# Residual transformer blocks: feed-forward, gated linear, cross, differential and selected attention

A Trainium2 kernel in Tile, and a series of changes to it. Each change is traced through the code, then its result is given.

The kernel runs a chain of residual blocks over 512 tokens of 1024 features; the residual lies in eight [128, 512] tiles `net.xt`, features on partitions and tokens on columns. Weights arrive by DMA in `wraw`, `split` divides them into a float32r high and low part on the scalar and vector engines, and `mm3` adds three matmul products in a PSUM bank. Norm scales over features on partitions come from `colsum`, which sums squares over the partitions with a matmul against `ones`, copies the result to SBUF and transposes it so that tokens lie on partitions. `Slots` hands out single-buffer slots and PSUM banks, taking the first allowed entry of `idle` and returning to its end. Generators are interleaved by `weave`, and semaphores derived from the tile accesses order the engines.

## The inputs

The reference program's inputs, by name, type and shape:

~~~text
x: float32 [1, 512, 1024]
mem: float32 [1, 256, 1024]
ffn1_norm: float32 [1, 1024]
ffn1_w_gate: float32 [1, 1024, 2816]
ffn1_w_up: float32 [1, 1024, 2816]
ffn1_w_down: float32 [1, 2816, 1024]
mix_norm: float32 [1, 1024]
w_in: float32 [1, 1024, 3104]
gate_fwd_w: float32 [1, 16, 256]
gate_fwd_b: float32 [1, 256]
gate_bwd_w: float32 [1, 16, 256]
gate_bwd_b: float32 [1, 256]
gla_norm: float32 [1, 512]
conv_w: float32 [1, 3, 512]
conv_b: float32 [1, 512]
w_out: float32 [1, 1024, 1024]
xattn_norm: float32 [1, 1024]
mem_norm: float32 [1, 1024]
xattn_w_q: float32 [1, 1024, 1024]
xattn_w_kv: float32 [1, 1024, 2048]
xattn_w_o: float32 [1, 1024, 1024]
ffn2_norm: float32 [1, 1024]
ffn2_w_gate: float32 [1, 1024, 2816]
ffn2_w_up: float32 [1, 1024, 2816]
ffn2_w_down: float32 [1, 2816, 1024]
final_norm: float32 [1024]
positions_2: int32 [1, 512]
norm_mix_2: float32 [2, 1024]
norm_mlp_2: float32 [2, 1024]
mlp_w1_2: float32 [2, 1024, 4096]
mlp_w2_2: float32 [2, 4096, 1024]
diff_w_in_2: float32 [1, 1024, 3072]
diff_q_norm_2: float32 [1, 64]
diff_k_norm_2: float32 [1, 64]
diff_lam_q1_2: float32 [1, 64]
diff_lam_k1_2: float32 [1, 64]
diff_lam_q2_2: float32 [1, 64]
diff_lam_k2_2: float32 [1, 64]
diff_subln_2: float32 [1, 128]
diff_w_out_2: float32 [1, 1024, 1024]
dsa_w_in_2: float32 [1, 1024, 2376]
dsa_cq_norm_2: float32 [1, 256]
dsa_w_uq_2: float32 [1, 256, 1024]
dsa_w_uq_idx_2: float32 [1, 256, 512]
dsa_q_norm_2: float32 [1, 64]
dsa_k_norm_2: float32 [1, 64]
dsa_w_out_2: float32 [1, 1024, 1024]
~~~

## The kernel

This version passes the check below. Parts that the changes do not touch are left out, as marked.

~~~python
from collections import deque
from contextlib import ExitStack
import numpy as np
import concourse.bass as bass
import concourse.tile as tile
from concourse import mybir
from concourse.masks import make_identity
F32 = mybir.dt.float32
F32R = mybir.dt.float32r
I32 = mybir.dt.int32
AF = mybir.ActivationFunctionType
ALU = mybir.AluOpType
AX = mybir.AxisListType
P = 128
T = 512
D = 1024
ND = 8
EPS = 1e-6
BIG = 1e30
FILL = -3.0e38
MARK = -3.4e38
THR = -3.2e38
VEC = {}
# ... lines 24 to 30 left out
NVEC = _off
def layout(i):
    f = {n: np.asarray(a) for n, a in i.items()}
    def fm(w):
        k, n = w.shape
        return np.ascontiguousarray(w.reshape(k // P, P, n // P, P).transpose(2, 1, 0, 3))
    def tm(w, width, kt=2):
        k, n = w.shape
        return np.ascontiguousarray(
            w.reshape(k // (kt * P), kt, P, n // width, width).transpose(3, 0, 2, 1, 4))
    def cols(v):
        return v.reshape(-1, P).T
    def act(x):
        n = x.shape[0]
        return np.ascontiguousarray(x.T.reshape(ND, P, n).transpose(1, 0, 2))
    lam = [f["diff_lam_q1_2"][0], f["diff_lam_k1_2"][0], f["diff_lam_q2_2"][0],
           f["diff_lam_k2_2"][0]]
    def spread(v):
        v = np.concatenate(v)
        return np.ascontiguousarray(np.broadcast_to(v[None], (P, v.shape[0])))
    def groups(a, b, n):
        return [np.concatenate([a[:, g * n:(g + 1) * n], b[:, g * n:(g + 1) * n]], 1)
                for g in range(a.shape[1] // n)]
    heads = ("diff_q_norm_2", "diff_k_norm_2", "dsa_q_norm_2", "dsa_k_norm_2")
    def tail(v):
        return np.concatenate([np.ones(16, v.dtype), v[16:]] * 2)
    def turned(q, k):
        a, b = f[q][0], f[k][0]
        own = [v[0:16] for v in (a, b) for _ in range(4)]
        other = [np.concatenate([v[8:16], v[0:8]]) for v in (a, b) for _ in range(4)]
        return spread(own + other)
# ... lines 62 to 79 left out
    return {
# ... lines 81 to 87 left out
        "sgain": turned("dsa_q_norm_2", "dsa_k_norm_2"),
        "gate": gate.reshape(33, 512),
        "tri": tri.astype(np.float32),
        "f1g": fm(f["ffn1_w_gate"][0]), "f1u": fm(f["ffn1_w_up"][0]), "f1d": fm(f["ffn1_w_down"][0]),
        "f2g": fm(f["ffn2_w_gate"][0]), "f2u": fm(f["ffn2_w_up"][0]), "f2d": fm(f["ffn2_w_down"][0]),
        "wq": fm(wi[:, 0:256]), "wk": fm(wi[:, 256:512]), "wv": tm(wi[:, 512:1024], 512),
        "wr": fm(wi[:, 1024:1536]),
        "wz": np.ascontiguousarray(wi[:, 1536:1568].reshape(8, P, 32).transpose(1, 0, 2)),
        "wbg": fm(wi[:, 1568:2080]), "wcg": fm(wi[:, 2080:2592]), "wxv": fm(wi[:, 2592:3104]),
        "wo": fm(f["w_out"][0]),
# ... lines 98 to 100 left out
        "m2a": fm(f["mlp_w1_2"][1]), "m2b": fm(f["mlp_w2_2"][1]),
        "dqk": np.concatenate([tm(w, 512) for w in groups(dw[:, 0:1024], dw[:, 1024:2048], 256)]),
        "dv": tm(dw[:, 2048:3072], 256, 4), "do": fm(f["diff_w_out_2"][0]),
        "skv": np.concatenate([tm(w, 512) for w in groups(sw[:, 256:1280], sw[:, 1280:2304], 256)]),
        "si": tm(np.concatenate([sw[:, 0:256], sw[:, 2304:2376]], axis=1), 328),
        "suq": tm(f["dsa_w_uq_2"][0], 256), "sui": tm(f["dsa_w_uq_idx_2"][0], 512),
        "so": fm(f["dsa_w_out_2"][0]),
    }
class Slots:
    def __init__(self, pool, shape, tag, n):
        self.pool, self.shape, self.tag = pool, shape, tag
        self.idle = deque(range(n))
        self.held = {}
    def take(self, dt, name, among=None):
        i = next((s for s in self.idle if among is None or s in among), None)
        if i is None:
            raise MemoryError(f"no {self.tag} for {name}: " + " ".join(sorted(t.name for _, t in self.held.values())))
        self.idle.remove(i)
        t = self.pool.tile(self.shape, dt, name=name, tag=f"{self.tag}{i}", bufs=1)
        if TRACE and self.tag == "g": print(name, len(self.idle))
        self.held[id(t)] = (i, t)
        return t
    def give(self, t):
        i, _ = self.held.pop(id(t))
        self.idle.append(i)
class Net:
    def __init__(self, ctx, tc, d):
# ... lines 128 to 130 left out
        pool = lambda n, **k: ctx.enter_context(tc.tile_pool(name=n, bufs=1, **k))
        self.cp = pool("const")
        self.xp = pool("resid")
        self.wp = pool("weights")
        self.sp = pool("small")
        self.slots = Slots(pool("slots"), [P, T], "g", NG)
        self.bigs = Slots(pool("bigs"), [P, 4, T], "b", NB)
        self.keeps = Slots(pool("keeps"), [P, 32], "k", NK)
        self.banks = Slots(pool("banks", space=bass.MemoryType.PSUM), [P, T], "p", 8)
        self.setA, self.setB = range(8), range(8)
        self.ahead = deque()
        self.silu = None
        self.cos = None
        self.xt = [self.xp.tile([P, T], F32, name=f"x{j}", tag=f"x{j}") for j in range(ND)]
        self.vec = self.cp.tile([P, NVEC], F32, name="vec")
        nc.scalar.dma_start(self.vec, d["vec"])
        nc.scalar.preload_act_table_set("silu_and_others")
        self.ident = self.cp.tile([P, P], F32, name="ident")
        make_identity(nc, self.ident)
        self.ones = self.cp.tile([P, 32], F32, name="ones")
        nc.vector.memset(self.ones, 1.0)
    def uid(self, n):
        self.count += 1
        return f"{n}_{self.count}"
    def g(self, n="g", dt=F32):
        return self.slots.take(dt, self.uid(n))
    def r(self, n="r"):
        return self.slots.take(F32R, self.uid(n))
    def pair(self, n="r"):
        return self.r(n + "h"), self.r(n + "l")
    def big(self, n="b", dt=F32R):
        return self.bigs.take(dt, self.uid(n))
    def keep(self, n="k"):
        return self.keeps.take(F32, self.uid(n))
    def acc(self, n="a"):
        return self.banks.take(F32, self.uid(n), self.setA)
    def aux(self, n="x"):
        return self.banks.take(F32, self.uid(n), self.setB)
    def free(self, *tiles):
        for t in tiles:
            if isinstance(t, (list, tuple)):
                self.free(*t)
                continue
            for s in (self.slots, self.bigs, self.keeps, self.banks):
                if id(t) in s.held:
                    s.give(t)
                    break
            else:
                raise KeyError("not a held buffer")
    def small(self, n="s"):
        self.count += 1
        return self.sp.tile([P, 32], F32, name=f"{n}_{self.count}", tag=f"s{self.count % NS}", bufs=1)
    def wide(self, n="w"):
        self.count += 1
        return self.sp.tile([P, 128], F32, name=f"{n}_{self.count}", tag=f"w{self.count % NWIDE}", bufs=1)
    def col(self, name, j=0):
        o, _ = VEC[name]
        return self.vec[:, o + j:o + j + 1]
    def load_set(self, name):
        with ExitStack() as c:
            if self.silu is not None:
                c.enter_context(self.tc.issue_after(self.silu.ins))
            return self.nc.scalar.preload_act_table_set(name).ins
    def split(self, src, hi, lo):
        self.nc.scalar.copy(hi, src)
        self.nc.vector.tensor_tensor(lo, src, hi.bitcast(F32), ALU.subtract)
    def fetch(self, ap):
        n = int(np.prod(ap.shape[1:]))
        names = "abcd"[:len(ap.shape) - 1]
        lay = f"p ({' '.join(names)}) -> p {' '.join(names)}"
        dims = dict(zip(names[1:], ap.shape[2:]))
        raw = self.wp.tile([P, 1024], F32, name=self.uid("wraw"), tag="wraw", bufs=NRAW)
        self.nc.sync.dma_start(raw[:, :n].rearrange(lay, **dims), ap)
        return raw, n, lay, dims
    def parts(self, chunk):
        raw, n, lay, dims = chunk
        hi = self.wp.tile([P, 1024], F32R, name=self.uid("whi"), tag="whi", bufs=NW)
        lo = self.wp.tile([P, 1024], F32R, name=self.uid("wlo"), tag="wlo", bufs=NW)
        self.split(raw[:, :n], hi[:, :n], lo[:, :n])
        return tuple(t[:, :n].rearrange(lay, **dims) for t in (hi, lo))
    def load(self, ap):
        if self.ahead:
            return self.ahead.popleft()
        return self.parts(self.fetch(ap))
    def mm3(self, out, lh, ll, rh, rl, start, stop):
        mm = self.nc.tensor.matmul
        mm(out, lh, rh, start=start, stop=False)
        mm(out, lh, rl, start=False, stop=False)
        mm(out, ll, rh, start=False, stop=stop)
    def dense(self, out, ap, X):
        nk = len(X)
        wh, wl = self.load(ap)
        for k, (xh, xl) in enumerate(X):
            self.mm3(out, wh[:, k, :], wl[:, k, :], xh, xl, k == 0, k == nk - 1)
    def dense_rows(self, outs, src, X):
        nc_, _, kt, w = src.shape
        nk = len(X)
        for c in range(nc_):
            wh, wl = self.load(src[c])
            for k2 in range(kt):
                k = kt * c + k2
                xh, xl = X[k]
                for tb, o in enumerate(outs):
                    s = slice(tb * P, (tb + 1) * P)
                    self.mm3(o, xh[:, s], xl[:, s], wh[:, k2, :], wl[:, k2, :],
                             k == 0, k == nk - 1)
            yield
    def rsqrt(self, a, n, out=None):
        nc = self.nc
        y = self.small("y") if out is None else out
        t = self.small("t")
        y, t, a = y[:, :n], t[:, :n], a[:, :n]
        nc.vector.tensor_scalar(y.bitcast(I32), a.bitcast(I32), 1, None, ALU.logical_shift_right)
        nc.vector.tensor_scalar(y.bitcast(I32), y.bitcast(I32), -1, 0x5F3759DF, ALU.mult, ALU.add)
        for _ in range(3):
            nc.vector.tensor_tensor(t, y, y, ALU.mult)
            nc.vector.scalar_tensor_tensor(t, t, -0.5, a, ALU.mult, ALU.mult)
            nc.vector.scalar_tensor_tensor(y, t, 1.5, y, ALU.add, ALU.mult)
        return y
    def meanvar(self, s, n, width):
        a = self.small("ms")
        self.nc.vector.tensor_scalar(a[:, :n], s, 1.0 / width, EPS, ALU.mult, ALU.add)
        return a
    def colsum(self, bank, sq, n=4):
        nc, m = self.nc, 32 * n
        row = self.wide("cs")
        for tb in range(n):
            r = slice(32 * tb, 32 * tb + 32)
            nc.tensor.matmul(bank[r, 0:P], self.ones, sq[:, tb * P:(tb + 1) * P],
                             start=True, stop=True)
        nc.scalar.copy(row[0:m, :], bank[0:m, 0:P])
        nc.tensor.transpose(bank[:, P:P + m], row[0:m, :], self.ident[0:m, 0:m])
        return bank[:, P:P + m].rearrange("p (b c) -> p b c", c=32)[:, :, 0]
    def rowcast(self, out, y, n=4):
        for tb in range(n):
            self.nc.tensor.transpose(out[:, tb * P:(tb + 1) * P],
                                     y[:, tb:tb + 1].to_broadcast([P, P]), self.ident)
    def row(self, y):
        rp, row = self.aux("rp"), self.g("row")
        self.rowcast(rp, y)
        self.nc.scalar.copy(row, rp)
        self.free(rp)
        return row
def weave(tc, main, fill, rate, lead=None):
    due = 0.0
    while True:
        if lead:
            with tc.high_priority(offset=int(lead)):
                if next(main, DONE) is DONE:
                    break
# ... lines 281 to 288 left out
def ahead(probe, turned, product, depth):
    due = deque()
    units = [(i, qb) for i in range(2) for qb in range(4)]
    for u in range(len(units) + depth):
        if u < len(units):
            due.append((*units[u], probe(*units[u])))
        if u >= depth:
            i, qb, e = due.popleft()
            turned(i, qb, e)
            if qb == 3:
                yield
                product(i)
        yield
def run(gen):
    for _ in gen:
        pass
def chain(*gens):
    for g in gens:
        yield from g
class Prep:
    def __init__(self, net, gain, gain2=None):
        self.net, self.gain, self.gain2 = net, gain, gain2
        self.X = [None] * ND
        self.acc = None
        self.acc2 = None
        if gain2 is not None:
            o, w = VEC[gain]
            o2, _ = VEC[gain2]
            self.gg = net.keep("gg")
            net.nc.vector.tensor_tensor(self.gg[:, :w], net.vec[:, o:o + w],
                                        net.vec[:, o2:o2 + w], ALU.mult)
    def add(self, j):
        self.operand(j)
        self.squares(j)
    def operand(self, j):
        net, nc = self.net, self.net.nc
        x = net.xt[j]
        gc = net.col(self.gain, j) if self.gain2 is None else self.gg[:, j:j + 1]
        hi, lo = net.pair("x")
        nc.scalar.activation(hi, x, AF.Copy, scale=gc)
        nc.vector.scalar_tensor_tensor(lo, x, gc, hi.bitcast(F32), ALU.mult, ALU.subtract)
        self.X[j] = (hi, lo)
    def squares(self, j):
        net, x = self.net, self.net.xt[j]
        self.acc = self.square(self.acc, x, None)
        if self.gain2 is not None:
            self.acc2 = self.square(self.acc2, x, net.col(self.gain, j))
    def square(self, acc, x, scale):
        net, nc = self.net, self.net.nc
        sq = net.g("sq")
        if scale is None:
            nc.scalar.activation(sq, x, AF.Square)
        else:
            nc.scalar.activation(sq, x, AF.Square, scale=scale)
        if acc is None:
            return sq
        nc.vector.tensor_tensor(acc, acc, sq, ALU.add)
        net.free(sq)
        return acc
    def done(self, want_row=True):
        net, nc = self.net, self.net.nc
        pt = net.aux("ss")
        ss = net.colsum(pt, self.acc)
        net.free(self.acc)
        if self.gain2 is not None:
            ss2 = net.colsum(pt[:, 256:512], self.acc2)
            net.free(self.acc2, self.gg)
        self.tok = net.keep("tok")
        y = net.rsqrt(net.meanvar(ss, 4, D), 4, self.tok)
        self.first = None
        if self.gain2 is not None:
            self.first = net.row(y)
            t, y2 = net.small("t2")[:, 0:4], net.small("y2")
            nc.vector.tensor_tensor(t, y, y, ALU.mult)
            nc.vector.tensor_tensor(t, ss2, t, ALU.mult)
            y2 = net.rsqrt(net.meanvar(t, 4, D), 4, y2)
            nc.vector.tensor_tensor(y, y2, y, ALU.mult)
        net.free(pt)
        self.row = net.row(y) if want_row else None
        return self
    def drop(self):
        self.net.free(self.X)
    def drop_scales(self):
        self.net.free(self.tok)
        if self.row is not None:
            self.net.free(self.row)
def pieces(n, m):
    k = -(-n // m)
    cut = [n * i // k for i in range(k + 1)]
    return list(zip(cut, cut[1:]))
def updown(net, prep, nf, hidden, down_src, scale, nxt, out=None):
    nc = net.nc
    prep.done()
    parts = pieces(nf, 8)
    net.setA = net.setB = range(8)
    def up(a, b, big):
        hid = []
        if big:
            tiles = [net.big("hb") for _ in range(4)]
        for n, f in enumerate(range(a, b)):
            if big:
                hi, lo = tiles[n // 4][:, n % 4, :], tiles[2 + n // 4][:, n % 4, :]
            else:
                hi, lo = net.pair("h")
            hidden(f, prep, hi, lo)
            hid.append((hi, lo))
        return hid, (tiles if big else hid)
    def down(a, b, hid, last):
        for j in range(ND):
            pd = net.acc("pd")
            net.dense(pd, down_src[j, :, a:b, :], hid[0])
            if scale is None:
                nc.vector.tensor_tensor(net.xt[j], pd, net.xt[j], ALU.add)
            else:
                nc.vector.scalar_tensor_tensor(net.xt[j], pd, scale, net.xt[j], ALU.mult, ALU.add)
            net.free(pd)
            if last:
                if nxt is not None:
                    nxt.add(j)
                if out is not None:
                    nc.sync.dma_start(out[:, j, :], net.xt[j])
        net.free(hid[1])
    pend = None
    for i, (a, b) in enumerate(parts):
        hid = up(a, b, i % 2 == 1)
        if i == len(parts) - 1:
            prep.drop()
        if pend is not None:
            down(*pend, False)
        pend = (a, b, hid)
    prep.drop_scales()
    down(*pend, True)
def ffn(net, prep, wg, wu, wd, nxt):
    nc, d = net.nc, net.d
    def hidden(f, prep, hi, lo):
        pg, pu = net.acc("pg"), net.acc("pu")
        net.dense(pg, d[wg][f], prep.X)
        net.dense(pu, d[wu][f], prep.X)
        t, u = net.g("t"), net.g("u")
        nc.vector.tensor_tensor(t, pg, prep.row, ALU.mult)
        net.silu = nc.scalar.activation(t, t, AF.Silu)
        nc.vector.tensor_tensor(u, pu, prep.row, ALU.mult)
        nc.vector.tensor_tensor(u, u, t, ALU.mult)
        net.split(u, hi, lo)
        net.free(pg, pu, t, u)
    updown(net, prep, 22, hidden, d[wd], 0.5, nxt)
def mlp(net, prep, w1, w2, nxt, out=None):
    nc, d = net.nc, net.d
    def hidden(f, prep, hi, lo):
        pu = net.acc("pu")
        net.dense(pu, d[w1][f], prep.X)
        t = net.g("t")
        nc.vector.tensor_tensor(t, pu, prep.row, ALU.mult)
        nc.vector.scalar_tensor_tensor(t, t, 0.0, t, ALU.max, ALU.mult)
        net.split(t, hi, lo)
        net.free(pu, t)
    updown(net, prep, 32, hidden, d[w2], None, nxt, out)
def project_out(net, src, X, ks, nxt):
    k0, k1 = ks
    nk = k1 - k0
    nj = max(1, ND // nk)
    for j in range(ND):
        if j % nj == 0:
            w = src[j:j + nj, :, k0:k1, :].rearrange("j p k c -> p j k c")
            wh, wl = net.load(w)
        pd = net.acc("pd")
        for k in range(nk):
            xh, xl = X[k0 + k]
            net.mm3(pd, wh[:, j % nj, k, :], wl[:, j % nj, k, :], xh, xl, k == 0, k == nk - 1)
        net.nc.vector.tensor_tensor(net.xt[j], pd, net.xt[j], ALU.add)
        net.free(pd)
        if nxt is not None:
            nxt.add(j)
        yield
    net.free(X[k0:k1])
def gla_head(net, h, L, tri, dup, V, O, oss):
    nc = net.nc
    mm = nc.tensor.matmul
    q, k = dup["wq", h], dup["wk", h]
    pb = net.aux("pb")
    for tb in range(4):
        s = slice(tb * P, (tb + 1) * P)
        mm(pb[0:64, s], L[tb][:, h * P:h * P + 64], tri[:, 0, :], start=True, stop=True)
        mm(pb[64:128, s], L[tb][:, h * P + 64:h * P + P], tri[:, 1, :], start=True, stop=True)
    bl, dec = net.small("bl"), net.small("dec")
    pbv = pb.rearrange("p (n c) -> p n c", c=64)
# ... lines 475 to 490 left out
    for p in range(4):
        s = slice(p * P, (p + 1) * P)
        mm(pa[0][:, s], kin[0:64, s], qin[0:64, s], start=True, stop=True)
        mm(pa[1][:, s], kin[64:128, s], qin[64:128, s], start=True, stop=True)
    net.free(kin)
    at, ab = net.g("at"), net.g("ab")
# ... lines 497 to 505 left out
    for tb in range(4):
        s = slice(tb * P, (tb + 1) * P)
        nc.tensor.transpose(pk[:, s], kst[:, s], net.ident)
    net.free(kst)
    nc.scalar.copy(kt, pk)
    net.free(pk)
    yield
    pd = [net.aux("pds") for _ in range(2)]
    for n in range(8):
        o = (n % 2) * 64
        mm(pd[n % 2][:, (n // 2) * P:(n // 2 + 1) * P],
           kt[o:o + 64, (n // 2) * P:(n // 2 + 1) * P],
           V[n // 2][o:o + 64, h * P:(h + 1) * P], start=True, stop=True)
    net.free(kt)
    S = [net.g("S") for _ in range(2)]
    st = lambda rows, n: S[n // 4][rows, (n % 4) * P:(n % 4 + 1) * P]
    nc.vector.memset(st(slice(0, 64), 0), 0.0)
    nc.vector.memset(st(slice(64, 128), 7), 0.0)
    for n in range(7):
        m = 7 - n
        for lo, a, b in ((0, n, n + 1), (64, m, m - 1)):
            r = slice(lo, lo + 64)
            nc.vector.scalar_tensor_tensor(st(r, b), st(r, a), dec[r, a:a + 1],
                                           pd[a % 2][r, (a // 2) * P:(a // 2 + 1) * P],
                                           ALU.mult, ALU.add)
    net.free(pd)
    yield
    po = net.aux("po")
    for p in range(4):
        s = slice(p * P, (p + 1) * P)
        mm(po[:, s], V[p][:, h * P:(h + 1) * P], at[:, s], start=True, stop=False)
        for n in (2 * p, 2 * p + 1):
            c = slice(n * 64, n * 64 + 64)
            mm(po[:, c], st(slice(0, P), n), qin[:, c], start=False, stop=n % 2 == 1)
    net.free(at, qin, S)
    o, sq = net.g("o"), net.g("osq")
    nc.scalar.copy(o, po)
    nc.scalar.activation(sq, po, AF.Square)
    net.free(po)
    pt = net.aux("pt")
    nc.vector.tensor_copy(oss[:, 4 * h:4 * h + 4], net.colsum(pt, sq))
    net.free(sq, pt)
    O.append(o)
    yield
def conv(net, X, R, C):
    nc, d = net.nc, net.d
    for i in range(4):
        u, y, t = net.g("cu"), net.g("cy"), net.g("ct")
        pc = net.acc("pc")
        net.dense(pc, d["wcg"][i], X)
        nc.vector.tensor_tensor(u, pc, R, ALU.mult)
        net.free(pc)
        yield
        px = net.acc("px")
        net.dense(px, d["wxv"][i], X)
        nc.vector.tensor_tensor(t, px, R, ALU.mult)
        nc.vector.tensor_tensor(u, t, u, ALU.mult)
# ... lines 563 to 569 left out
        pg = net.acc("pg")
        net.dense(pg, d["wbg"][i], X)
        nc.vector.tensor_tensor(t, pg, R, ALU.mult)
        nc.vector.tensor_tensor(y, y, t, ALU.mult)
# ... lines 574 to 578 left out
def out_gate(net, X, R, SR):
    nc, d = net.nc, net.d
    for i in range(4):
        pr = net.acc("pr")
        net.dense(pr, d["wr"][i], X)
        t, e = net.g("rt"), net.g("re")
        nc.vector.tensor_tensor(t, pr, R, ALU.mult)
# ... lines 586 to 592 left out
def mixing(net, prep, nxt, kv):
    nc, d = net.nc, net.d
    mm = nc.tensor.matmul
    prep.done()
    R, tok, X = prep.row, prep.tok, prep.X
    net.setA, net.setB = range(4), range(4, 8)
    gate, tri_ = net.g("gatew"), net.g("tri")
    nc.scalar.dma_start(gate[0:33, :], d["gate"])
    tri = tri_[:, 0:256].rearrange("p (a c) -> p a c", a=2)
    nc.scalar.dma_start(tri, d["tri"])
    pz, zt = net.acc("pz"), net.g("zt")
    net.dense(pz[0:32, :], d["wz"], X)
    nc.vector.tensor_tensor(zt[0:32, :], pz[0:32, :], R[0:32, :], ALU.mult)
    nc.vector.memset(zt[32:33, :], 1.0)
    net.free(pz)
    L = []
    pre = net.load_set("natural_log_exp_and_others")
    for tb in range(4):
        pl = net.aux("pl")
        mm(pl, zt[0:33, tb * P:(tb + 1) * P], gate[0:33, :], start=True, stop=True)
        t, l = net.g("t"), net.g("L")
        with net.tc.issue_after(pre):
            nc.scalar.activation(t, pl, AF.Abs)
        nc.scalar.activation(t, t, AF.Exp, scale=-1.0)
        nc.scalar.activation(t, t, AF.Ln, bias=1.0)
        nc.vector.scalar_tensor_tensor(l, pl, 0.0, t, ALU.min, ALU.subtract)
        net.free(pl, t)
        L.append(l)
    net.free(zt, gate)
    dup = {}
    for i in range(2):
        for w, sc in (("wq", 0.125), ("wk", 1.0)):
            pq = net.acc("pq")
            net.dense(pq, d[w][i], X)
            for s in range(2):
                t = net.g("dup")
# ... lines 629 to 636 left out
    V = []
    for tb in range(4):
        v = net.g("v")
        nc.scalar.activation(v, pv[tb], AF.Copy, scale=tok[:, tb:tb + 1])
        V.append(v)
    net.free(pv)
    O, C, SR = [], [], []
    oss = net.keep("oss")
    def rest():
        yield from conv(net, X, R, C)
        yield from out_gate(net, X, R, SR)
        prep.drop()
        prep.drop_scales()
        yield from kv.operand()
        yield from project_out(net, d["wo"], [None] * 4 + C, (4, 8), None)
        yield from kv.build()
    def heads():
        for h in range(4):
            yield from gla_head(net, h, L, tri, dup, V, O, oss)
        net.free(L, V, tri_)
        y = net.rsqrt(net.meanvar(oss[:, 0:16], 16, P), 16, oss)
        while len(SR) < 4:
            yield
        for h in range(4):
# ... lines 661 to 670 left out
            yield
        net.free(oss)
    A = []
    weave(net.tc, heads(), rest(), RATE['mix'], LEAD['mix'])
    net.setA = net.setB = range(8)
    run(project_out(net, d["wo"], A, (0, 4), nxt))
class MemKV:
    def __init__(self, net):
        self.net = net
        self.ready = False
    def operand(self):
        net, nc, d = self.net, self.net.nc, self.net.d
        M = 256
        self.m = [net.pair("m") for _ in range(4)]
        acc = net.g("msq")
        self.X = []
        for j in range(ND):
            raw = net.g("mraw")
            nc.sync.dma_start(raw[:, 0:M], d["mem"][:, j, :])
            s = slice((j % 2) * M, (j % 2 + 1) * M)
            h, l = self.m[j // 2][0][:, s], self.m[j // 2][1][:, s]
            gc = net.col("mem", j)
            nc.scalar.activation(h, raw[:, 0:M], AF.Copy, scale=gc)
            nc.vector.scalar_tensor_tensor(l, raw[:, 0:M], gc, h.bitcast(F32), ALU.mult, ALU.subtract)
            self.X.append((h, l))
            if j == 0:
                nc.scalar.activation(acc[:, 0:M], raw[:, 0:M], AF.Square)
            else:
                nc.scalar.activation(raw[:, 0:M], raw[:, 0:M], AF.Square)
                nc.vector.tensor_tensor(acc[:, 0:M], acc[:, 0:M], raw[:, 0:M], ALU.add)
            net.free(raw)
            if j % 2:
                yield
        pt = net.aux("mss")
        ss = net.colsum(pt, acc, 2)
        net.free(acc)
        self.tok = net.keep("mtok")
        net.rsqrt(net.meanvar(ss, 2, D), 2, self.tok)
        net.free(pt)
        rp, self.row = net.aux("mrp"), net.g("mrow")
        net.rowcast(rp, self.tok, 2)
        nc.scalar.copy(self.row[:, 0:M], rp[:, 0:M])
        net.free(rp)
        yield
    def build(self):
        net, nc, d = self.net, self.net.nc, self.net.d
        M = 256
        X, row, tok, m = self.X, self.row, self.tok, self.m
        self.tiles = [net.big("mem") for _ in range(4)]
        kh, kl, vh, vl = self.tiles
        self.K, self.V = [], {}
        for f in range(ND):
            pk, t = net.acc("mk"), net.g("mkt")
            net.dense(pk[:, 0:M], d["xk"][f], X)
            nc.vector.tensor_tensor(t[:, 0:M], pk[:, 0:M], row[:, 0:M], ALU.mult)
            s = slice((f % 2) * M, (f % 2 + 1) * M)
            h, l = kh[:, f // 2, s], kl[:, f // 2, s]
            net.split(t[:, 0:M], h, l)
            net.free(pk, t)
            self.K.append((h, l))
            if f % 2:
                yield
        net.free(row)
        for half in range(2):
            pv = [net.acc("mv") for _ in range(2)]
            yield from net.dense_rows(pv, d["xv"][half], X)
            for tb in range(2):
                t = net.g("mvt")
                nc.scalar.activation(t, pv[tb], AF.Copy, scale=tok[:, tb:tb + 1])
                h, l = vh[:, 2 * tb + half, :], vl[:, 2 * tb + half, :]
                net.split(t, h, l)
                net.free(t)
                self.V[tb, half] = (h, l)
            net.free(pv)
        net.free(m, tok)
        self.ready = True
def cross(net, prep, kv, nxt):
    nc, d = net.nc, net.d
# ... lines 749 to 752 left out
    R, X = prep.row, prep.X
    net.setA, net.setB = range(3), range(3, 8)
    O, Q = [], {}
    def query(h):
        Q[h] = []
        for i in range(2):
            pq, t = net.acc("pq"), net.g("qt")
            net.dense(pq, d["xq"][2 * h + i], X)
            nc.vector.tensor_tensor(t, pq, R, ALU.mult)
            hi, lo = net.pair("q")
# ... lines 763 to 769 left out
    def attend(h):
# ... lines 771 to 790 left out
        PT = [net.pair("pt") for _ in range(2)]
# ... lines 792 to 814 left out
def rope_tables(net):
# ... lines 816 to 818 left out
    pos = net.cp.tile([P, 4], I32, name="pos")
    nc.scalar.dma_start(pos, d["pos"])
    inv = net.cp.tile([P, 8], F32, name="inv")
# ... lines 822 to 841 left out
    net.cos = net.cp.tile([P, 4, 16], F32, name="cos")
    net.sin = net.cp.tile([P, 4, 16], F32, name="sin")
# ... lines 844 to 853 left out
def rope(net, t, cos, sin, nh):
    nc = net.nc
    v = t.rearrange("p (h c) -> p h c", c=64)
    a = net.wide("ra")[:, 0:nh * 16].rearrange("p (h c) -> p h c", c=16)
    b = net.wide("rb")[:, 0:nh * 16].rearrange("p (h c) -> p h c", c=16)
    nc.vector.tensor_tensor(a, v[:, :, 0:16], cos, ALU.mult)
    nc.vector.tensor_tensor(b[:, :, 0:8], v[:, :, 8:16], sin[:, :, 0:8], ALU.mult)
    nc.vector.tensor_tensor(b[:, :, 8:16], v[:, :, 0:8], sin[:, :, 8:16], ALU.mult)
    nc.vector.tensor_tensor(v[:, :, 0:16], a, b, ALU.add)
def plain_rope(net, t, tb, nh):
    c = lambda x: x[:, tb, None, :].to_broadcast([P, nh, 16])
    rope(net, t, c(net.cos), c(net.sin), nh)
def gained_tables(net, src):
    nc = net.nc
    gt, ct, st = net.g("gt"), net.g("ct"), net.g("st")
    nc.scalar.dma_start(gt[:, 0:256], src)
    v = lambda t: t.rearrange("p (t h c) -> p t h c", h=8, c=16)
    g = gt[:, 0:256].rearrange("p (s h c) -> p s h c", s=2, c=16)
    for tb in range(4):
        c = lambda x: x[:, tb, None, :].to_broadcast([P, 8, 16])
        nc.vector.tensor_tensor(v(ct)[:, tb], g[:, 0], c(net.cos), ALU.mult)
        nc.vector.tensor_tensor(v(st)[:, tb], g[:, 1], c(net.sin), ALU.mult)
    net.free(gt)
    return ct, st
def turn_heads(net, rows, ss, tabs):
    nc = net.nc
    y = net.rsqrt(net.meanvar(ss, 32, 64), 32, ss)
# ... lines 881 to 911 left out
def scores(net, ps, q, k, qb, n):
    s = slice(qb * P, (qb + 1) * P)
    for parts in (((0, 0), (0, 1)), ((1, 0),)):
        for c in range(2):
            f = slice(c * 64, c * 64 + 64)
            for a, b in parts:
                net.nc.tensor.matmul(ps[c][:, 0:n], q[a][f, s], k[b][f, 0:n],
                                     start=a + b == 0, stop=a == 1)
def spread(net, pt, e, n, qb, ah, al=None):
    nc = net.nc
    nb = n // P
    for kb in range(nb):
        s = slice(kb * P, (kb + 1) * P)
        nc.tensor.transpose(pt[:, s], e[:, s], net.ident)
    pv = pt[:, 0:n].rearrange("p (k q) -> p k q", q=P)
    q = slice(qb * P, (qb + 1) * P)
    nc.scalar.copy(ah[:, 0:nb, q], pv)
    if al is not None:
        nc.vector.tensor_tensor(al[:, 0:nb, q], pv, ah[:, 0:nb, q].bitcast(F32), ALU.subtract)
def values(net, src, X, tok, out):
    nc = net.nc
    ps = [net.acc("pv") for _ in range(4)]
# ... lines 934 to 945 left out
def weigh(net, po, V, c, w, ah, al):
    for kb in range(4):
        vh, vl, o = V[kb]
        s = slice(kb * P, T)
        v = slice(o + c, o + c + w)
        net.mm3(po[0:w, s], vh[:, v], vl[:, v], ah[:, kb, s], al[:, kb, s],
                kb == 0, kb == 3)
def diff(net, prep, nxt):
# ... lines 954 to 976 left out
    def project(g):
# ... lines 978 to 981 left out
        for tb in range(4):
            t, q = net.g("hr"), net.g("hq")
            sc = tok[:, tb:tb + 1]
            nc.scalar.activation(q, ps[tb], AF.Square, scale=sc)
            nc.scalar.activation(t, ps[tb], AF.Copy, scale=sc)
            nc.vector.tensor_reduce(ss[:, tb * 8:tb * 8 + 8], q.rearrange("p (h c) -> p h c", c=64),
                                    AX.X, ALU.add)
            net.free(q, ps[tb])
            rows.append(t)
        yield
        yield from turn_heads(net, [(t, None) for t in rows], ss, tabs)
        V[g] = []
        yield from values(net, d["dv"][g], X, tok, V[g])
        if g == 3:
            prep.drop()
            net.free(tabs, tok)
        for c in range(2):
            Q[2 * g + c] = turn(net, rows, c, net.col("gdq"))
# ... lines 1000 to 1002 left out
    def attend(g):
        oss, l0 = net.keep("oss"), net.keep("l0")
        O, A = [], {}
        def probe(i, qb):
# ... lines 1007 to 1029 left out
        def turned(i, qb, e):
            pt = net.aux("t")
            spread(net, pt, e, (qb + 1) * P, qb, *A[i])
            net.free(pt, e)
        def product(i):
            h = 2 * g + i
            net.free(Q.pop(h), K.pop(h))
            po = net.aux("po")
            weigh(net, po, V[g], i * P, P, *A[i])
            net.free(A.pop(i))
            o, sq = net.g("o"), net.g("osq")
            nc.scalar.copy(o, po)
            nc.scalar.activation(sq, po, AF.Square)
            net.free(po)
            pt = net.aux("pt")
            nc.vector.tensor_copy(oss[:, 4 * i:4 * i + 4], net.colsum(pt, sq))
            net.free(sq, pt)
            O.append(o)
        yield from ahead(probe, turned, product, DEPTH[0])
        for v in V.pop(g)[::2]:
            net.free(v[0:2])
        r, t = net.small("r"), net.small("t")
        nc.vector.reciprocal(r[:, 0:8], l0[:, 0:8])
        nc.vector.tensor_tensor(t[:, 0:8], r[:, 0:8], r[:, 0:8], ALU.mult)
        nc.vector.tensor_tensor(t[:, 0:8], t[:, 0:8], oss[:, 0:8], ALU.mult)
        y = net.rsqrt(net.meanvar(t[:, 0:8], 8, P), 8, oss)
        nc.vector.scalar_tensor_tensor(y, y, 1.0 - lam_init, r[:, 0:8], ALU.mult, ALU.mult)
        for i in range(2):
            rp = net.aux("rp")
            net.rowcast(rp, y[:, 4 * i:4 * i + 4])
            nc.vector.scalar_tensor_tensor(O[i], O[i], net.col("subln"), rp, ALU.mult, ALU.mult)
# ... lines 1061 to 1063 left out
            out[2 * g + i] = (hi, lo)
        net.free(O, oss, l0)
        yield
    run(project(0))
# ... lines 1068 to 1077 left out
def dsa(net, prep, nxt):
    nc, d = net.nc, net.d
    prep.done(want_row=False)
    tok, X = prep.tok, prep.X
    net.setA, net.setB = range(4), range(4, 8)
    tabs = gained_tables(net, d["sgain"])
    pi = [net.acc("pi") for _ in range(4)]
    run(net.dense_rows([p[:, 0:328] for p in pi], d["si"][0], X))
    ss, widx = net.keep("iss"), net.keep("widx")
    rows = []
    q = net.g("iq")
    for tb in range(4):
        t = net.g("ir")
        sc = tok[:, tb:tb + 1]
        nc.scalar.activation(t[:, 0:328], pi[tb][:, 0:328], AF.Copy, scale=sc)
        nc.scalar.activation(q[:, 0:256], pi[tb][:, 0:256], AF.Square, scale=sc,
                             accum_out=ss[:, tb:tb + 1])
        nc.scalar.activation(q[:, 256:320], pi[tb][:, 256:320], AF.Square, scale=sc,
                             accum_out=ss[:, 4 + tb:5 + tb])
        nc.vector.tensor_scalar(widx[:, tb * 8:tb * 8 + 8], t[:, 320:328],
                                float(8 ** -0.5 * 64 ** -0.5), None, ALU.mult)
        rows.append(t)
    net.free(pi, q)
    a = net.small("ia")
    nc.vector.tensor_scalar(a[:, 0:4], ss[:, 0:4], 1.0 / 256, EPS, ALU.mult, ALU.add)
    nc.vector.tensor_scalar(a[:, 4:8], ss[:, 4:8], 1.0 / 64, EPS, ALU.mult, ALU.add)
    y = net.rsqrt(a, 8, ss)
    pc = [net.aux("pc") for _ in range(2)]
    pk = net.aux("pk")
    for tb in range(4):
        t = rows[tb]
        s = slice(tb * P, (tb + 1) * P)
        nc.vector.tensor_scalar(t[:, 0:256], t[:, 0:256], y[:, tb:tb + 1], None, ALU.mult)
        for c in range(2):
# ... lines 1112 to 1117 left out
    CQ = []
# ... lines 1119 to 1137 left out
    QI = []
# ... lines 1139 to 1165 left out
    def best(qb):
        n = (qb + 1) * P
        sc = bias[qb][:, 0:n]
        top = net.keep("best")
        for i in range(16):
            nc.vector.max(top[:, 0:8], sc)
            nc.vector.match_replace(sc, top[:, 0:8], sc, MARK)
            if i % 2:
                yield
        nc.vector.tensor_scalar(sc, sc, THR, BIG, ALU.is_gt, ALU.mult)
        net.free(top)
    KV = {}
# ... lines 1178 to 1247 left out
        def turned(i, qb, E):
            for c, e in enumerate(E):
                pt = net.aux("t")
                spread(net, pt, e, (qb + 1) * P, qb, at[i][c])
                net.free(pt, e)
# ... lines 1253 to 1287 left out
TRACE = False
DEPTH = [2, 2]
DONE = object()
LEAD = dict(diff=0, idx=0, dsa=0, mix=0, cross=0)
RATE = dict(diff=0.64, idx=0.55, dsa=1.0, mix=1.6, cross=0.6)
NG = 53
NB = 4
NK = 14
NS = 48
NWIDE = 6
NRAW = 3
NW = 3
ALL = ("ffn1", "mix", "cross", "ffn2", "diff", "mlp1", "dsa", "mlp2")
# ... lines 1301 to 1344 left out
def kernel(**inputs):
# ... lines 1346 to 1350 left out
    for name, a in arrays.items():
        feed[f"in_{name}_dram"] = a
        d[name] = nc.dram_tensor(f"in_{name}_dram", a.shape, mybir.dt.from_np(a.dtype),
                                 kind="ExternalInput").ap()
    d["out"] = nc.dram_tensor("out_0_dram", (P, ND, T), F32, kind="ExternalOutput").ap()
# ... lines 1356 to 1361 left out
~~~

## The check

Each version is built for the chip and then run in the instruction-level simulator with its race detector on. The run must end, and the outputs must be finite and agree with the reference within bounds. A version can fail by a data race (a PSUM bank conflict among them), a semaphore race, a deadlock, NaN or inf, wrong values, a read of memory that it has not written, or a refusal by the build. The simulator fills memory that was never written with NaN and refuses most reads of bytes that still belong to an earlier tile. Tile gives a tile its slot at its first write; tiles of one tag take their slots in the order in which the code first writes them, while other ready work may be reordered; a deadlock over slots is found when the kernel is built.

## Change 1, to the kernel above

~~~diff
--- before.py
+++ after.py
@@ -147,7 +147,7 @@
         nc.scalar.preload_act_table_set("silu_and_others")
         self.ident = self.cp.tile([P, P], F32, name="ident")
         make_identity(nc, self.ident)
-        self.ones = self.cp.tile([P, 32], F32, name="ones")
+        self.ones = self.cp.tile([P, 1], F32, name="ones")
         nc.vector.memset(self.ones, 1.0)
     def uid(self, n):
         self.count += 1
@@ -252,15 +252,10 @@
         self.nc.vector.tensor_scalar(a[:, :n], s, 1.0 / width, EPS, ALU.mult, ALU.add)
         return a
     def colsum(self, bank, sq, n=4):
-        nc, m = self.nc, 32 * n
-        row = self.wide("cs")
         for tb in range(n):
-            r = slice(32 * tb, 32 * tb + 32)
-            nc.tensor.matmul(bank[r, 0:P], self.ones, sq[:, tb * P:(tb + 1) * P],
-                             start=True, stop=True)
-        nc.scalar.copy(row[0:m, :], bank[0:m, 0:P])
-        nc.tensor.transpose(bank[:, P:P + m], row[0:m, :], self.ident[0:m, 0:m])
-        return bank[:, P:P + m].rearrange("p (b c) -> p b c", c=32)[:, :, 0]
+            self.nc.tensor.matmul(bank[:, tb:tb + 1], sq[:, tb * P:(tb + 1) * P], self.ones,
+                                  start=True, stop=True)
+        return bank[:, 0:n]
     def rowcast(self, out, y, n=4):
         for tb in range(n):
             self.nc.tensor.transpose(out[:, tb * P:(tb + 1) * P],
@@ -702,10 +697,10 @@
             if j % 2:
                 yield
         pt = net.aux("mss")
-        ss = net.colsum(pt, acc, 2)
+        net.colsum(pt, acc, 2)
         net.free(acc)
         self.tok = net.keep("mtok")
-        net.rsqrt(net.meanvar(ss, 2, D), 2, self.tok)
+        net.rsqrt(net.meanvar(pt[:, 0:2], 2, D), 2, self.tok)
         net.free(pt)
         rp, self.row = net.aux("mrp"), net.g("mrow")
         net.rowcast(rp, self.tok, 2)
~~~

The change makes `ones` one column wide and has `colsum` use each block of `sq` as the stationary operand, writing sums straight into columns `0:n` of the bank without the copy and transpose; `MemKV.operand` reads `pt[:, 0:2]`. Two things are to be checked: whether column `tb` holds block `tb`'s token sums on all partitions, and whether finished columns survive later `start=True` matmuls in that bank.

A matmul computes `lhsT.T @ rhs`. With `sq[:, tb * P:(tb + 1) * P]` stationary (128 features by 128 tokens) and `ones` moving (128 by 1), the output is 128 partitions by one column, and partition p of column `tb` is the feature sum of token 128·tb + p. That is the layout the old transposed view delivered. In `MemKV.operand`, `acc[:, 0:M]` holds 256 tokens, so `n` = 2 fills columns 0 and 1 on all 128 partitions, and `meanvar` finds all of `pt[:, 0:2]` written.

The bank is 512 fp32 words, one 2 KiB zero region, and every matmul here has `start=True`. The Trainium skill, "PSUM — Partial Sum Buffer", states that such a matmul clears written bits over the bank and leaves the data. Each column is finished by a single matmul with `stop=True`, and nothing accumulates onto it afterwards, so a cleared bit changes nothing. In `done`, the sums of `acc2` land in columns 256 to 259 and leave columns 0 to 3 as they were.

Verdict: it passes the check.

Result: the version passed the check.

## Change 2, to the kernel above

~~~diff
--- before.py
+++ after.py
@@ -702,10 +702,10 @@
             if j % 2:
                 yield
         pt = net.aux("mss")
-        ss = net.colsum(pt, acc, 2)
+        net.colsum(pt, acc, 2)
         net.free(acc)
         self.tok = net.keep("mtok")
-        net.rsqrt(net.meanvar(ss, 2, D), 2, self.tok)
+        net.rsqrt(net.meanvar(pt[:, 0:2], 2, D), 2, self.tok)
         net.free(pt)
         rp, self.row = net.aux("mrp"), net.g("mrow")
         net.rowcast(rp, self.tok, 2)
@@ -1042,7 +1042,8 @@
             nc.scalar.activation(sq, po, AF.Square)
             net.free(po)
             pt = net.aux("pt")
-            nc.vector.tensor_copy(oss[:, 4 * i:4 * i + 4], net.colsum(pt, sq))
+            net.colsum(pt, sq)
+            nc.vector.tensor_copy(oss[:, 4 * i:4 * i + 4], pt[:, 0:4])
             net.free(sq, pt)
             O.append(o)
         yield from ahead(probe, turned, product, DEPTH[0])
~~~

The change leaves `colsum` as it is but ignores its return value in `MemKV.operand` and in the `product` of `diff`, which now read `pt[:, 0:2]` and `pt[:, 0:4]`. Two things are to be checked: whether `pt[:, 0:2]` is written with token sums on every partition that `meanvar` reads, and whether `pt[:, 0:4]` holds the four blocks' token sums when copied into `oss`.

In `colsum`, `r = slice(32 * tb, 32 * tb + 32)` selects the output rows of each matmul. With `n` = 2 these are partitions 0 to 31 and 32 to 63 of columns 0 to 127, and the transpose writes `bank[:, P:P + m]`, columns 128 to 191. Partitions 64 to 127 of columns 0 and 1 receive nothing in this tile. `meanvar` takes `pt[:, 0:2]` on all 128 partitions. In `mixing`, `aux` takes from banks 4 to 7, and "ffn1" has already filled all eight banks with [128, 512] accumulators, so those partitions of the two columns still belong to an earlier tile, and the read is refused. On a chip `tok` would be built from leftovers.

In `diff`, `n` = 4 does write all 128 partitions of `pt[:, 0:4]`, but row 32·b + r, column c holds the sum of token 128·b + c, so `oss` would get misplaced sums. That second fault comes later: `rest` in `mixing` runs `kv.operand()`, and `ALL` puts "mix" before "diff".

Verdict: it reads memory that it has not written, or goes out of bounds.

Result: the version read memory that it had not written, or went out of bounds.

~~~text
RuntimeError: Attempt to read data for psum tensor mss_644_3835 (id: 124) accessed memory that's potentially conflicting with
  - pa_629_3750 (line 119, 
~~~

## Change 3, on top of change 1

This one passes the check and is taken as given; some later changes start from it.

~~~diff
--- before.py
+++ after.py
@@ -697,10 +697,10 @@
             if j % 2:
                 yield
         pt = net.aux("mss")
-        net.colsum(pt, acc, 2)
+        ss = net.colsum(pt, acc, 2)
         net.free(acc)
         self.tok = net.keep("mtok")
-        net.rsqrt(net.meanvar(pt[:, 0:2], 2, D), 2, self.tok)
+        net.rsqrt(net.meanvar(ss, 2, D), 2, self.tok)
         net.free(pt)
         rp, self.row = net.aux("mrp"), net.g("mrow")
         net.rowcast(rp, self.tok, 2)
~~~

## Change 4, on top of change 3

~~~diff
--- before.py
+++ after.py
@@ -604,7 +604,7 @@
     pre = net.load_set("natural_log_exp_and_others")
     for tb in range(4):
         pl = net.aux("pl")
-        mm(pl, zt[0:33, tb * P:(tb + 1) * P], gate[0:33, :], start=True, stop=True)
+        mm(pl, zt[0:97, tb * P:(tb + 1) * P], gate[0:97, :], start=True, stop=True)
         t, l = net.g("t"), net.g("L")
         with net.tc.issue_after(pre):
             nc.scalar.activation(t, pl, AF.Abs)
~~~

The change widens the contraction of the gate matmul in `mixing` from rows `0:33` to rows `0:97` of both `zt` and `gate`. Two things are to be checked: whether rows 33 to 96 of `zt` and `gate` are written in these tiles before the matmul reads them, and whether the products of those added rows contribute exactly zero to `pl`.

`zt` is written by two printed lines: `nc.vector.tensor_tensor(zt[0:32, :], pz[0:32, :], R[0:32, :], ALU.mult)` covers rows 0 to 31 and `nc.vector.memset(zt[32:33, :], 1.0)` covers row 32. `gate` is filled by `nc.scalar.dma_start(gate[0:33, :], d["gate"])`, from a source reshaped to 33 rows. The matmul now reads rows 0 to 96 of both, so 64 rows of each operand have no writer in these tiles.

Both tiles come from `slots`. `take` picks the front of `idle` and `give` appends, so the first 53 takes are 53 different slots. "ffn1" alone takes `t` and `u` 22 times, 30 slots for the hidden pairs of its first and third pieces, and more. Rows 33 to 96 of `zt` therefore still belong to an earlier tile, and the read is refused. `zt`, the stationary operand, sits in the array before `gate` streams past, so it is met first.

For the second place, nothing zeroes these rows in either operand. On a chip, products of leftovers would be added into `pl`.

Verdict: it reads memory that it has not written, or goes out of bounds.

Result: the version read memory that it had not written, or went out of bounds.

~~~text
RuntimeError: Attempt to read data for sbuf tensor zt_414_2568 (id: 357) accessed memory that's potentially conflicting with
  - xl_13_128 (line 119, 
~~~

## Change 5, on top of change 1

~~~diff
--- before.py
+++ after.py
@@ -195,19 +195,18 @@
         self.nc.scalar.copy(hi, src)
         self.nc.vector.tensor_tensor(lo, src, hi.bitcast(F32), ALU.subtract)
     def fetch(self, ap):
-        n = int(np.prod(ap.shape[1:]))
-        names = "abcd"[:len(ap.shape) - 1]
-        lay = f"p ({' '.join(names)}) -> p {' '.join(names)}"
-        dims = dict(zip(names[1:], ap.shape[2:]))
+        _, nk, w = ap.shape
+        n = nk * w
         raw = self.wp.tile([P, 1024], F32, name=self.uid("wraw"), tag="wraw", bufs=NRAW)
-        self.nc.sync.dma_start(raw[:, :n].rearrange(lay, **dims), ap)
-        return raw, n, lay, dims
+        self.nc.sync.dma_start(raw[:, :n].rearrange("p (k c) -> p k c", c=w), ap)
+        return raw, n, w
     def parts(self, chunk):
-        raw, n, lay, dims = chunk
+        raw, n, w = chunk
         hi = self.wp.tile([P, 1024], F32R, name=self.uid("whi"), tag="whi", bufs=NW)
         lo = self.wp.tile([P, 1024], F32R, name=self.uid("wlo"), tag="wlo", bufs=NW)
         self.split(raw[:, :n], hi[:, :n], lo[:, :n])
-        return tuple(t[:, :n].rearrange(lay, **dims) for t in (hi, lo))
+        v = lambda t: t[:, :n].rearrange("p (k c) -> p k c", c=w)
+        return v(hi), v(lo)
     def load(self, ap):
         if self.ahead:
             return self.ahead.popleft()
@@ -251,11 +250,10 @@
         a = self.small("ms")
         self.nc.vector.tensor_scalar(a[:, :n], s, 1.0 / width, EPS, ALU.mult, ALU.add)
         return a
-    def colsum(self, bank, sq, n=4):
+    def colsum(self, out, sq, n=4):
         for tb in range(n):
-            self.nc.tensor.matmul(bank[:, tb:tb + 1], sq[:, tb * P:(tb + 1) * P], self.ones,
+            self.nc.tensor.matmul(out[:, tb:tb + 1], sq[:, tb * P:(tb + 1) * P], self.ones,
                                   start=True, stop=True)
-        return bank[:, 0:n]
     def rowcast(self, out, y, n=4):
         for tb in range(n):
             self.nc.tensor.transpose(out[:, tb * P:(tb + 1) * P],
@@ -343,19 +341,19 @@
     def done(self, want_row=True):
         net, nc = self.net, self.net.nc
         pt = net.aux("ss")
-        ss = net.colsum(pt, self.acc)
+        net.colsum(pt, self.acc)
         net.free(self.acc)
         if self.gain2 is not None:
-            ss2 = net.colsum(pt[:, 256:512], self.acc2)
+            net.colsum(pt[:, 4:8], self.acc2)
             net.free(self.acc2, self.gg)
         self.tok = net.keep("tok")
-        y = net.rsqrt(net.meanvar(ss, 4, D), 4, self.tok)
+        y = net.rsqrt(net.meanvar(pt[:, 0:4], 4, D), 4, self.tok)
         self.first = None
         if self.gain2 is not None:
             self.first = net.row(y)
             t, y2 = net.small("t2")[:, 0:4], net.small("y2")
             nc.vector.tensor_tensor(t, y, y, ALU.mult)
-            nc.vector.tensor_tensor(t, ss2, t, ALU.mult)
+            nc.vector.tensor_tensor(t, pt[:, 4:8], t, ALU.mult)
             y2 = net.rsqrt(net.meanvar(t, 4, D), 4, y2)
             nc.vector.tensor_tensor(y, y2, y, ALU.mult)
         net.free(pt)
@@ -440,16 +438,9 @@
     updown(net, prep, 32, hidden, d[w2], None, nxt, out)
 def project_out(net, src, X, ks, nxt):
     k0, k1 = ks
-    nk = k1 - k0
-    nj = max(1, ND // nk)
     for j in range(ND):
-        if j % nj == 0:
-            w = src[j:j + nj, :, k0:k1, :].rearrange("j p k c -> p j k c")
-            wh, wl = net.load(w)
         pd = net.acc("pd")
-        for k in range(nk):
-            xh, xl = X[k0 + k]
-            net.mm3(pd, wh[:, j % nj, k, :], wl[:, j % nj, k, :], xh, xl, k == 0, k == nk - 1)
+        net.dense(pd, src[j, :, k0:k1, :], X[k0:k1])
         net.nc.vector.tensor_tensor(net.xt[j], pd, net.xt[j], ALU.add)
         net.free(pd)
         if nxt is not None:
@@ -538,7 +529,8 @@
     nc.scalar.activation(sq, po, AF.Square)
     net.free(po)
     pt = net.aux("pt")
-    nc.vector.tensor_copy(oss[:, 4 * h:4 * h + 4], net.colsum(pt, sq))
+    net.colsum(pt, sq)
+    nc.vector.tensor_copy(oss[:, 4 * h:4 * h + 4], pt[:, 0:4])
     net.free(sq, pt)
     O.append(o)
     yield
@@ -1037,7 +1029,8 @@
             nc.scalar.activation(sq, po, AF.Square)
             net.free(po)
             pt = net.aux("pt")
-            nc.vector.tensor_copy(oss[:, 4 * i:4 * i + 4], net.colsum(pt, sq))
+            net.colsum(pt, sq)
+            nc.vector.tensor_copy(oss[:, 4 * i:4 * i + 4], pt[:, 0:4])
             net.free(sq, pt)
             O.append(o)
         yield from ahead(probe, turned, product, DEPTH[0])
~~~

The change restricts `fetch` and `parts` to three-dimensional slices, drops the return value of `colsum`, moves the second sums in `done` to `pt[:, 4:8]`, and has `project_out` call `dense` for each `j`. Two things are to be checked: whether every slice reaching `fetch` has three dimensions, and whether `pt[:, 0:4]` keeps its sums while `colsum` writes `pt[:, 4:8]` in the same bank.

`fm` returns four dimensions, so `d[wg][f]` is [128, k/128, 128], and `down_src[j, :, a:b, :]` also keeps three. `d["wz"]` is (128, 8, 32). `dense_rows` unpacks four dimensions from `src`, so `src[c]` is (128, kt, w). The one printed slice with four dimensions was built in `project_out`, which now hands `dense` the slice `src[j, :, k0:k1, :]`. Its block k is weight block k0 + k, paired with `X[k0:k1][k]`. For two free dimensions, "p (k c) -> p k c" with `c=w` is what the general pattern produced, and nk·w is at most 1024.

In `done`, the two calls issue eight one-column matmuls into columns 0 to 3 and 4 to 7 of one bank. By the Trainium skill, "PSUM — Partial Sum Buffer", `start=True` clears written bits and not data, and no later matmul accumulates onto a finished column. `pt` stays held until `net.free(pt)`, after the read of `pt[:, 4:8]`, so `net.row(y)` takes another bank. The copies into `oss` read `pt[:, 0:4]`, the four columns `colsum` fills.

Verdict: it passes the check.

Result: the version passed the check.

## Change 6, on top of change 3

~~~diff
--- before.py
+++ after.py
@@ -355,7 +355,7 @@
             self.first = net.row(y)
             t, y2 = net.small("t2")[:, 0:4], net.small("y2")
             nc.vector.tensor_tensor(t, y, y, ALU.mult)
-            nc.vector.tensor_tensor(t, ss2, t, ALU.mult)
+            nc.vector.tensor_tensor(t, pt[:, 4:8], t, ALU.mult)
             y2 = net.rsqrt(net.meanvar(t, 4, D), 4, y2)
             nc.vector.tensor_tensor(y, y2, y, ALU.mult)
         net.free(pt)
~~~

The change makes `Prep.done` read the second set of sums from `pt[:, 4:8]` instead of from `ss2`, the value returned by `colsum`. Two things are to be checked: whether `pt[:, 4:8]` is where the `colsum` of `self.acc2` writes its sums, and whether `pt` remains held and unchanged while `net.row(y)` takes and frees its own bank before that read.

In the version it starts from, `colsum` writes `bank[:, tb:tb + 1]` relative to the view it is given. The first call gets `pt` and fills columns 0 to 3. The second is `ss2 = net.colsum(pt[:, 256:512], self.acc2)`, so its four matmuls fill columns 256 to 259 of `pt`. Columns 4 to 7 have no writer in this tile. The `start=True` flags do not supply one: the Trainium skill, "PSUM — Partial Sum Buffer", states that they clear written bits over the bank and not data.

`nc.vector.tensor_tensor(t, pt[:, 4:8], t, ALU.mult)` therefore reads bytes left by an earlier tile of the bank, and such a read is refused. On a chip, leftovers would enter `t`, then `y2` and `tok`, so the harm is real.

The second place holds. `pt` stays in `held` until `net.free(pt)` after this read, so the `aux("rp")` inside `net.row(y)` gets a different bank. Holding the bank does not help, because the four columns were never filled.

Verdict: it reads memory that it has not written, or goes out of bounds.

Result: the version read memory that it had not written, or went out of bounds.

~~~text
RuntimeError: Attempt to read data for psum tensor ss_1454_8285 (id: 296) accessed memory that's potentially conflicting with
  - pd_1390_7951 (line 119, 
~~~

## Change 7, to the kernel above

~~~diff
--- before.py
+++ after.py
@@ -445,16 +445,9 @@
     updown(net, prep, 32, hidden, d[w2], None, nxt, out)
 def project_out(net, src, X, ks, nxt):
     k0, k1 = ks
-    nk = k1 - k0
-    nj = max(1, ND // nk)
     for j in range(ND):
-        if j % nj == 0:
-            w = src[j:j + nj, :, k0:k1, :].rearrange("j p k c -> p j k c")
-            wh, wl = net.load(w)
         pd = net.acc("pd")
-        for k in range(nk):
-            xh, xl = X[k0 + k]
-            net.mm3(pd, wh[:, j % nj, k, :], wl[:, j % nj, k, :], xh, xl, k == 0, k == nk - 1)
+        net.dense(pd, src[j, :, k0:k1, :], X[k0:k1])
         net.nc.vector.tensor_tensor(net.xt[j], pd, net.xt[j], ALU.add)
         net.free(pd)
         if nxt is not None:
~~~

The change makes `project_out` load one weight slice for each `j` through `dense`, where it loaded a slice covering `nj` output blocks and called `mm3` itself. Two things are to be checked: whether `src[j, :, k0:k1, :]` pairs block by block with `X[k0:k1]` at every call, and whether the chunks that `load` pops from `self.ahead` match the new order and count of loads.

`fm` stores `wo` as [output block, 128, input block, 128]. `src[j, :, k0:k1, :]` is then [128, nk, 128], with input block k0 + k at index k. `dense` pairs `wh[:, k, :]` with element k of `X[k0:k1]`, which is `X[k0 + k]`, as the old loop did. For `(4, 8)` these are the four entries of `C` behind four `None`; for `(0, 4)` they are the entries of `A`. With nk = 4, `start` is true at k = 0 and `stop` at k = 3, so each `pd` gets the same twelve products in the same order.

`__init__` sets `self.ahead = deque()`, and `load` pops only when it holds something; otherwise `self.parts(self.fetch(ap))` fetches the slice its caller names. No printed line puts anything into it, in `project_out` and `dense` or elsewhere. With nk = 4 there are now eight loads of 512 words in place of four of 1024, each within the 1024-word `wraw`. A chunk's matmuls are all emitted before the next load and before the `yield`, so the three buffers each of `wraw`, `whi` and `wlo` are released by work already issued.

Verdict: it passes the check.

Result: the version passed the check.
